# A change to a kernel

A Trainium2 kernel in Tile. Each change is traced through the code before it is run; then its result is given, and at the end why.

## The inputs

From the reference program:

~~~python
D_MODEL = 1024
BATCH = 1
SEQ = 512
DEPTH = 1
HG_HEADS = 4
HG_DK = 128
HG_DV = 128
HG_WIDTH = HG_HEADS * HG_DK
HG_CHUNK = 64
DA_HEADS = 4
DA_HEAD = 64
DA_VDIM = 2 * DA_HEAD
DA_QK_WIDTH = DA_HEADS * 2 * DA_HEAD
DA_WIDTH = DA_HEADS * DA_VDIM
Q_BLOCK = 128
ROPE_THETA = 10000.0
N_GROUPS = 4
EXPERTS_PER_GROUP = 8
N_EXPERTS = N_GROUPS * EXPERTS_PER_GROUP
TOP_K = 2
D_FF_EXPERT = 512
MOE_BLOCK = 128
EPS = 1e-6
IN_COLS = 4 * HG_WIDTH + 2 * DA_QK_WIDTH + DA_WIDTH + 2 * D_MODEL
N_MEM = 256
RMS_EPS = 1e-6
RW_HEADS = 8
RW_HEAD_DIM = 64
RW_WIDTH = RW_HEADS * RW_HEAD_DIM
RW_DECAY_LORA = 64
RW_AAA_LORA = 64
RW_GATE_LORA = 128
RW_GN_EPS = 64e-5
DSA_HEADS = 8
DSA_HEAD_DIM = 64
DSA_WIDTH = DSA_HEADS * DSA_HEAD_DIM
DSA_KV_RANK = 128
IDX_HEADS = 4
IDX_DIM = 64
IDX_TOPK_MAX = 256
X_HEADS = 4
X_HEAD_DIM = 256
X_WIDTH = X_HEADS * X_HEAD_DIM
N_EXPERTS_2 = N_GROUPS * EXPERTS_PER_GROUP
TOP_K_INNER = 2
D_EXPERT = 512
MOE_BLOCK_2 = 256
RW_COLS = sum(RW_SIZES)
def setup_inputs(seed=0):
    out = dict(first_inputs(seed))
    for name, value in second_inputs(seed + 1).items():
        if name != "x":
            out[name + "_2"] = value
    return out
def setup_inputs(seed=0):
    import zlib
    import numpy as np
    out = dict(_drawn_inputs(seed))
    spreads = {}
    factors = {'rw_w2_2': 5.525,
     'rw_a0_2': 3.102,
     'rw_k_k_2': 4.039,
     'rw_k_a_2': 3.235,
     'rw_ln_w_2': 3.67,
     'rw_ln_b_2': 5.35,
     'kv_norm_2': 5.374,
     'b_gate_2': 8.0,
     'norm_cross_2': 6.153,
     'norm_mem_2': 7.185,
     'b_router_g_2': 50.6,
     'b_router_e_2': 31.152,
     'norm_final_2': 7.755,
     'norm_ffn_2': 8.0}
    for name, (base, spread) in spreads.items():
        noise = np.random.default_rng([zlib.crc32(name.encode()), seed]).standard_normal(out[name].shape)
        drawn = base * np.exp(spread * noise) if base else spread * noise
        out[name] = jnp.asarray(drawn.astype(out[name].dtype))
    for name, factor in factors.items():
        out[name] = (out[name] * factor).astype(out[name].dtype)
    return out
~~~

## The kernel

This version passes the check below. Parts that the changes do not touch are left out, as marked.

~~~python
from contextlib import ExitStack
import math
import numpy as np
import concourse.bass as bass
import concourse.tile as tile
from concourse import mybir
import concourse._compat as _compat
def _quiet(msg, *args, **kwargs):
    pass
_compat.warn_once_per_call_stack = _quiet
_compat.log.warn_once_per_call_stack = _quiet
try:
    bass.log.warn_once_per_call_stack = _quiet
except Exception:
    pass
F32 = mybir.dt.float32
F32R = mybir.dt.float32r
BF = mybir.dt.bfloat16
I32 = mybir.dt.int32
U32 = mybir.dt.uint32
AF = mybir.ActivationFunctionType
ALU = mybir.AluOpType
AX = mybir.AxisListType
PSUM = bass.MemoryType.PSUM
T = 512
D = 1024
NEG = -1.0e30
def _slots(w, k0, n0):
    return w[k0 * 128:(k0 + 4) * 128, n0:n0 + 512].reshape(4, 128, 512).transpose(1, 0, 2).reshape(128, 2048)
def _blocks(w, n_list):
    return [_slots(w, k, n) for n in n_list for k in range(0, w.shape[0] // 128, 4)]
def _cols(v):
    return v.reshape(-1, 128).T
def _router(g, wg, we, bg, be):
    w = np.concatenate([g[wg][0], g[we][0]], axis=1)
    w = np.ascontiguousarray(w.reshape(8, 128, 36).transpose(1, 0, 2).reshape(128, 288))
    return w, np.concatenate([g[bg][0], g[be][0]]).reshape(1, 36)
def _experts(w1, w3, w2):
    out = np.empty((32, 6, 128, 4, 512), np.float32)
    for j, w in enumerate((w1, w3)):
        out[:, 2 * j:2 * j + 2] = w.reshape(32, 2, 4, 128, 512).transpose(0, 1, 3, 2, 4)
    out[:, 4:6] = w2.reshape(32, 4, 128, 2, 512).transpose(0, 3, 2, 1, 4)
    return out.reshape(32, 6, 128, 2048)
class Pack:
    def __init__(self):
        self.parts, self.at, self.n = [], {}, 0
    def add(self, name, a):
        self.at[name] = (self.n, a.shape[1])
        self.n += a.shape[1]
        self.parts.append(a)
    def array(self):
        return np.ascontiguousarray(np.concatenate(self.parts, axis=1), dtype=np.float32)
def prep(inp):
    g = {k: np.asarray(v) for k, v in inp.items()}
    A = {}
    A["x"] = np.ascontiguousarray(g["x"].reshape(4, 128, D))
    w = g["w_in"][0]
    order = [2048, 2560, 3072, 512, 0, 1024, 3584, 4096, 1536, 4608, 5120]
    s = _blocks(w, order)
    s += _blocks(g["w_branch_hg"][0], [0, 512])
    s += _blocks(g["w_branch_da"][0], [0, 512])
    s += _blocks(g["w_out"][0], [0, 512])
    A["wd1"] = np.stack(s)
    A["wr1"], A["br1"] = _router(g, "w_router_group", "w_router_expert", "b_router_group", "b_router_expert")
    A["wm1"] = _experts(g["w1"][0], g["w3"][0], g["w2"][0])
    p = Pack()
    p.add("norm_mix", _cols(g["norm_mix"][0]))
    p.add("hg_lb0", _cols(g["hg_lb"][0]))
    p.add("hg_lb1", _cols(g["hg_lb"][1]))
    p.add("hg_out_norm", _cols(g["hg_out_norm"][0]))
    p.add("da_out_norm", _cols(g["da_out_norm"][0]))
    p.add("norm_moe", _cols(g["norm_moe"][0]))
    A["cols1"] = p.array()
    qn, kn = g["da_q_norm"][0], g["da_k_norm"][0]
    sw = lambda v: np.concatenate([v[32:], v[:32]])
    A["rows1"] = np.concatenate([qn, kn, sw(qn), sw(kn), g["da_lambda"][0].reshape(-1)]).reshape(1, -1)
    w = g["w_in_2"][0]
    misc = np.concatenate([w[:, 1536:1792], w[:, 2432:2688]], axis=1)
    s = _blocks(misc, [0])
    ck = np.concatenate([w[:, 2688:2752], w[:, 2688:2752], w[:, 2304:2432], w[:, 2752:2756]], axis=1)
    ck = np.concatenate([ck, np.zeros((D, 252), np.float32)], axis=1)
    s += _blocks(ck, [0])
    s += _blocks(w, [1792, 0, 512, 1024])
    wpb = _blocks(g["w_proj_b_2"][0], [0, 512])
    s += _blocks(w, [2756, 3268, 3780, 4292])
    s += wpb
    s += _blocks(g["w_proj_a_2"][0], [0, 512])
    s += _blocks(g["w_out_2"][0], [0, 512])
    s += _blocks(g["w_ckv_2"][0], [0, 512, 1024, 1536])
    s += _blocks(g["w_cq_2"][0], [0, 512])
    s += _blocks(g["w_co_2"][0], [0, 512])
    A["wd2"] = np.stack(s)
    A["wr2"], A["br2"] = _router(g, "w_router_g_2", "w_router_e_2", "b_router_g_2", "b_router_e_2")
    if "w_e_gate_2" in g:
        A["wm2"] = _experts(g["w_e_gate_2"][0], g["w_e_up_2"][0], g["w_e_down_2"][0])
    p2 = Pack()
    for nm in ("norm_mix_2", "shift_mu_2", "rw_w0_2", "rw_a0_2", "rw_k_k_2", "rw_k_a_2", "rw_ln_w_2", "rw_ln_b_2",
               "b_gate_2", "norm_cross_2", "norm_mem_2", "norm_ffn_2"):
        p2.add(nm, _cols(g[nm][0]))
    p2.add("rw_r_k_2", _cols(g["rw_r_k_2"][0].reshape(-1)))
    A["cols2"] = p2.array()
    A["rows2"] = np.concatenate([g["kv_norm_2"][0], g["norm_final_2"]]).reshape(1, -1)
    A["mem"] = np.ascontiguousarray(g["mem_2"].reshape(2, 128, D))
    A["lora"] = np.concatenate([g["rw_w2_2"][0], g["rw_a2_2"][0]], axis=0)
    A["g2"] = np.ascontiguousarray(g["rw_g2_2"][0])
    wuk = g["w_uk_2"][0].transpose(1, 2, 0).reshape(4, 128, 128).transpose(1, 0, 2).reshape(128, 512)
    A["wukv"] = np.ascontiguousarray(np.concatenate([wuk, g["w_uv_2"][0].reshape(128, 512)], axis=1))
    pos = np.arange(T, dtype=np.float32)
    inv = (10000.0 ** (-np.arange(32, dtype=np.float32) / 32)).astype(np.float32)
    ang = pos[:, None] * inv[None, :]
    cs = np.cos(ang).astype(np.float32)
    sn = np.sin(ang).astype(np.float32)
    rope = np.concatenate([cs, cs, -sn, sn], axis=1)
    A["rope"] = np.ascontiguousarray(rope.reshape(4, 128, 128).transpose(1, 0, 2).reshape(128, 512))
    c = Pack()
    c.add("ident", np.eye(128, dtype=np.float32))
    i64 = np.arange(64)
    c.add("inc64", np.tile((i64[None, :] >= i64[:, None]).astype(np.float32), (2, 1)))
    c.add("reset", np.tile((np.arange(512) % 64 != 0).astype(np.float32)[None], (128, 1)))
    i = np.arange(128)
    c.add("negdiag", np.where(i[None, :] <= i[:, None], 0.0, NEG).astype(np.float32))
    cm = Pack()
    cm.add("iota", np.tile(np.arange(512, dtype=np.float32)[None], (128, 1)))
    cm.add("tri", (i[:, None] < i[None, :]).astype(np.float32))
    cm.add("pidx", i[:, None].astype(np.float32))
    cm.add("m64", np.tile(64.0 * np.arange(1, 8, dtype=np.float32)[None], (128, 1)))
    A["consts"] = c.array()
    A["constsm"] = cm.array()
    c2 = Pack()
    c2.add("bd64", np.kron(np.eye(2, dtype=np.float32), np.ones((64, 64), np.float32)))
    m = np.concatenate([i64[None, :] > i64[:, None], i64[None, :] >= i64[:, None]], axis=1).astype(np.float32)
    c2.add("mgram", np.tile(m, (2, 1)))
    A["consts2"] = c2.array()
    A["_at"] = {"cols1": p.at, "cols2": p2.at, "consts": c.at, "consts2": c2.at, "constsm": cm.at}
    return A
class Net:
    def __init__(self, tc, ins, out, at, dump=None):
        self.tc, self.nc, self.I, self.out, self.at = tc, tc.nc, ins, out, at
        self.dump = dump or {}
        self.es = ExitStack()
    def d(self, name, ap):
        if name in self.dump:
            self.nc.gpsimd.dma_start(self.dump[name], ap)
    def split(self, hi, lo, src, scale=None, lo_eng=None):
        self.nc.scalar.activation(hi, src, AF.Copy)
        (lo_eng or self.nc.vector).tensor_sub(lo, src, hi.bitcast(F32))
    def mm3(self, out, l, r, start, stop):
        nc = self.nc
        nc.tensor.matmul(out, l[0], r[0], start=start, stop=False)
        nc.tensor.matmul(out, l[0], r[1], start=False, stop=False)
        nc.tensor.matmul(out, l[1], r[0], start=False, stop=stop)
    def persistent(self, ring=2):
        tc, nc, es = self.tc, self.nc, self.es
        self.P = es.enter_context(tc.tile_pool(name="persist", bufs=1))
        self.ring = es.enter_context(tc.tile_pool(name="ring", bufs=ring))
        self.ps = es.enter_context(tc.tile_pool(name="ps", bufs=1, space=PSUM))
        P = self.P
        self.acc = P.tile([128, 4, D], F32, name="acc")
        n = sum(v[1] for v in self.at["consts"].values())
        self.cst = P.tile([128, n], F32, name="cst")
        self.dram = es.enter_context(tc.tile_pool(name="dram", bufs=1, space=bass.MemoryType.DRAM))
        self.eps = P.tile([128, 1], F32, name="eps")
        nc.vector.memset(self.eps, 1e-6)
    def c(self, name):
        o, n = self.at["consts"][name]
        return self.cst[:, o:o + n]
    def col(self, t, table, name):
        o, n = self.at[table][name]
        return t[:, o:o + n]
    def bank(self, tag, shape=(128, 512), bufs=1, dt=F32):
        return self.ps.tile(list(shape), dt, name="ps_" + tag, tag=tag, bufs=bufs)
    def _norm_tile(self, x, out, wk, junk=None):
        nc = self.nc
        ss = wk.tile([128, 2], F32, name="nrm_s", bufs=4)
        nc.scalar.activation(out if junk is None else junk, x, AF.Square, accum_out=ss[:, 0:1])
        nc.scalar.activation(ss[:, 1:2], ss[:, 0:1], AF.Sqrt, scale=1.0 / D, bias=self.eps)
        nc.vector.reciprocal(ss[:, 0:1], ss[:, 1:2])
        nc.vector.tensor_scalar(out, x, ss[:, 0:1], None, op0=ALU.mult)
    def _norm_tp(self, xs, gain, hi, lo):
        nc = self.nc
        banks = {}
        w = len(xs) * 128
        for t, x in enumerate(xs):
            for k in range(8):
                if t == 0:
                    banks[k] = self.bank("a", bufs=4) if k < 4 else self.bank("d%d" % (k - 4))
                nc.tensor.transpose(banks[k][:, t * 128:(t + 1) * 128], x[:, k * 128:(k + 1) * 128], self.c("ident"))
        for k in range(8):
            b = banks[k]
            nc.scalar.activation(hi[:, k, :w], b[:, :w], AF.Copy, scale=gain[:, k:k + 1])
            nc.vector.scalar_tensor_tensor(lo[:, k, :w], b[:, :w], gain[:, k:k + 1], hi[:, k, :w].bitcast(F32),
                                           op0=ALU.mult, op1=ALU.subtract)
    def wslot(self, src, pool=None):
        t = (pool or self.ring).tile([128, 4, 512], F32, name="wslot")
        self.nc.sync.dma_start(t, src.rearrange("p (k n) -> p k n", k=4))
        return t
    def plan(self, items, rings):
        assert not getattr(self, "todo", None) and not getattr(self, "ready", None)
        self.todo, self.ready, self.rings, self.turn = list(items), [], rings, 0
    def ahead(self, n, pool=None):
        while self.todo and len(self.ready) < n:
            p = pool or self.rings[self.turn % len(self.rings)]
            self.turn += 1
            self.ready.append(self.wslot(self.todo.pop(0), p))
    def next(self):
        self.ahead(1)
        return self.ready.pop(0)
    def dense(self, nk, act, mode, evac, wk, split_bufs=4, nt=4):
        nc = self.nc
        banks = [self.bank("d%d" % j) for j in range(4 if mode == "T" else nt)]
        for k in range(nk):
            if k % 4 == 0:
                raw = self.next()
            wh = wk.tile([128, 512], F32R, name="wh", bufs=split_bufs)
            wl = wk.tile([128, 512], F32R, name="wl", bufs=split_bufs)
            self.split(wh, wl, raw[:, k % 4, :])
            st, sp = k == 0, k == nk - 1
            ah, al = act[0][:, k, :], act[1][:, k, :]
            for j, b in enumerate(banks):
                c = slice(j * 128, (j + 1) * 128)
                if mode == "T":
                    self.mm3(b[:, :ah.shape[1]], (wh[:, c], wl[:, c]), (ah, al), st, sp)
                else:
                    self.mm3(b, (ah[:, c], al[:, c]), (wh, wl), st, sp)
        for j, b in enumerate(banks):
            evac(j, b)
    def dense1(self, before_out=None):
        tc, nc, I = self.tc, self.nc, self.I
        es = ExitStack()
        A = es.enter_context(tc.tile_pool(name="d1a", bufs=1))
        ex = ExitStack()
        B = ex.enter_context(tc.tile_pool(name="d1b", bufs=1, side="right"))
        wk = es.enter_context(tc.tile_pool(name="d1w", bufs=1))
        k4 = lambda shape: wk.tile(shape, F32, name="k4", bufs=3)
        k2 = lambda shape: wk.tile(shape, F32, name="k2", bufs=8)
        big = lambda tag, shape=(128, 4, 512), dt=F32: B.tile(list(shape), dt, name=tag, tag=tag)
        xin = big("C", (128, 4, D))
        for t in range(4):
            nc.sync.dma_start(xin[:, t, :], I["x"][t])
        nc.scalar.dma_start(self.cst, I["consts"])
        n = sum(v[1] for v in self.at["cols1"].values())
        cols = A.tile([128, n], F32, name="cols1")
        nc.scalar.dma_start(cols, I["cols1"])
        tmp = B.tile([128, 2048], F32, name="I", tag="I")
        rows = tmp[:, 0:512]
        r1 = I["rows1"]
        nc.gpsimd.dma_start(rows, bass.AP(tensor=r1.tensor, offset=r1.offset, ap=[[0, 128], [1, 512]]))
        rope = tmp[:, 512:1024].rearrange("p (t n) -> p t n", t=4)
        nc.gpsimd.dma_start(rope, I["rope"].rearrange("p (t n) -> p t n", t=4))
        col = lambda nm: self.col(cols, "cols1", nm)
        ident = self.c("ident")
        hT = [A.tile([128, 8, 512], F32R, name="hT%d" % i) for i in range(2)]
        for t in range(4):
            self._norm_tile(xin[:, t, :], xin[:, t, :], wk, junk=self.acc[:, t, :])
        self._norm_tp([xin[:, t, :] for t in range(4)], col("norm_mix"), hT[0], hT[1])
        raw = self.acc
        for i in range(2):
            self.dense(8, hT, "N",
                       lambda j, b, i=i: nc.scalar.activation(raw[:, j, i * 512:(i + 1) * 512], b, AF.Copy), wk)
        dv = big("B")
        self.dense(8, hT, "N", lambda j, b: nc.scalar.activation(dv[:, j, :], b, AF.Copy), wk)
        cc = tmp[:, 1024:1536].rearrange("p (t i d) -> p t i d", t=4, i=2)
        sx = tmp[:, 1536:2048].rearrange("p (t i d) -> p t i d", t=4, i=2)
        g4 = rows[:, 0:256].rearrange("p (s i d) -> p s i d", s=2, i=2)
        for i in range(2):
            nc.gpsimd.tensor_mul(cc[:, :, i, :], rope[:, :, 0:64], g4[:, 0, i][:, None, :].broadcast_to([128, 4, 64]))
            nc.gpsimd.tensor_mul(sx[:, :, i, :], rope[:, :, 64:128], g4[:, 1, i][:, None, :].broadcast_to([128, 4, 64]))
        lm = A.tile([128, 8], F32, name="lm")
        lt = k2([128, 2, 64])
        l4 = rows[:, 256:512].rearrange("p (a b d) -> p a b d", a=2, b=2)
        nc.vector.tensor_mul(lt, l4[:, :, 0, :], l4[:, :, 1, :])
        nc.vector.reduce_sum(lm[:, 0:2], lt, axis=AX.X)
        nc.scalar.activation(lm[:, 2:4], lm[:, 0:2], AF.Exp)
        nc.vector.tensor_sub(lm[:, 4:5], lm[:, 3:4], lm[:, 2:3])
        nc.vector.tensor_scalar(lm[:, 5:6], lm[:, 4:5], -(0.8 - 0.6 * math.exp(0.0)), None, op0=ALU.add)
        nlam = lm[:, 5:6]
        lb = A.tile([128, 4, 4], F32, name="lb")
        nc.vector.tensor_max(lb[:, 0, :], col("hg_lb0"), col("hg_lb1"))
        nc.vector.tensor_sub(lb[:, 1, :], col("hg_lb0"), lb[:, 0, :])
        nc.vector.tensor_sub(lb[:, 2, :], col("hg_lb1"), lb[:, 0, :])
        nc.scalar.activation(lb[:, 1:3, :], lb[:, 1:3, :], AF.Exp)
        nc.vector.tensor_add(lb[:, 0, :], lb[:, 1, :], lb[:, 2, :])
        nc.vector.reciprocal(lb[:, 3, :], lb[:, 0, :])
        nc.vector.tensor_mul(lb[:, 0, :], lb[:, 1, :], lb[:, 3, :])
        nc.vector.tensor_scalar(lb[:, 1, :], lb[:, 0, :], -0.5, 0.5, op0=ALU.mult, op1=ALU.add)
        nc.vector.tensor_add(lb[:, 2, :], lb[:, 0, :], lb[:, 1, :])
        gh = A.tile([128, 2], F32, name="gh")
        nc.vector.tensor_scalar(gh[:, 0:1], col("hg_out_norm"), 0.5, None, op0=ALU.mult)
        nc.vector.tensor_scalar(gh[:, 1:2], col("da_out_norm"), 1.0 - (0.8 - 0.6 * math.exp(0.0)), None, op0=ALU.mult)
        ones = A.tile([128, 128], F32, name="ones")
        nc.vector.memset(ones, 1.0)
        dgn = A.tile([128, 128], BF, name="dgn")
        nc.vector.tensor_copy(dgn, self.c("negdiag"))
        idb = A.tile([128, 128], BF, name="idb")
        nc.vector.tensor_copy(idb, ident)
        qkT = big("C", (128, 2, 4, 512))
        ss = A.tile([128, 4, 2, 8], F32, name="da_ss")
# ... lines 298 to 302 left out
        rr = A.tile([128, 4, 2, 8], F32, name="da_rr")
# ... lines 304 to 323 left out
        def out_norm(o, gcol):
            sq = k2([128, 512])
            nc.scalar.activation(sq, o, AF.Square)
            b = self.bank("a", bufs=4)
            nc.tensor.matmul(b, ones, sq, start=True, stop=True)
            r = k2([128, 512])
            nc.scalar.activation(sq, b, AF.Sqrt, scale=1.0 / 128, bias=self.eps)
            nc.vector.reciprocal(r, sq)
            nc.vector.scalar_tensor_tensor(sq, o, gcol, r, op0=ALU.mult, op1=ALU.mult)
            return sq
        yd = big("H", (128, 2, 4, 512), F32R)
        for h in range(4):
            aT = big("I")
            for i in range(4):
                n = (i + 1) * 128
                qs = slice(i * 128, n)
                st = wk.tile([128, 8], F32, name="da_st", bufs=4)
# ... lines 341 to 366 left out
            self.d("o_daT_%d" % h, od)
            self.split(yd[:, 0, h, :], yd[:, 1, h, :], out_norm(od, gh[:, 1:2]))
        th = big("D")
        self.dense(8, hT, "T", lambda j, b: nc.scalar.activation(th[:, j, :], b, AF.Tanh, scale=0.5), wk)
# ... lines 371 to 387 left out
        eend = A.tile([128, 4, 8], F32, name="eend")
# ... lines 389 to 408 left out
        S = wk.tile([128, 4, 128], F32, name="hgS", bufs=3)
        nc.vector.memset(S, 0.0)
        for m in range(4):
# ... lines 412 to 424 left out
            for p in range(2):
# ... lines 426 to 433 left out
                if 2 * m + p < 7:
# ... lines 435 to 437 left out
                    Sn = wk.tile([128, 4, 128], F32, name="hgS", bufs=3)
# ... lines 439 to 441 left out
                    S = Sn
        self.d("o_hgT", oT)
        gt = {}
        def gate(i, tag):
            gt[i] = av[:, (i - 2) * 2048:(i - 1) * 2048].rearrange("p (h t) -> p h t", h=4) if tag is None else big(tag)
            self.dense(8, hT, "T",
                       lambda j, b: nc.scalar.activation(gt[i][:, j, :], b, AF.Tanh, scale=0.5), wk)
# ... lines 449 to 451 left out
        on = {}
        def ev_og(j, b):
            s = k2([128, 512])
            nc.scalar.activation(s, b, AF.Tanh, scale=0.5)
            nc.vector.scalar_tensor_tensor(s, s, 1.0, b, op0=ALU.add, op1=ALU.mult)
            o = out_norm(oT[:, j, :], gh[:, 0:1])
            nc.gpsimd.tensor_mul(s, s, o)
            self.split(yh[:, 0, j, :], yh[:, 1, j, :], s)
        self.dense(8, hT, "T", ev_og, wk)
        gate(2, None)
        gate(3, None)
        mx = [A.tile([128, 8, 512], F32R, name="hT%d" % i, tag="hT%d" % i) for i in range(2)]
# ... lines 464 to 466 left out
            def ev_hg(j, b, i=i):
                nc.vector.scalar_tensor_tensor(m1[i][:, j, :], gt[i][:, j, :], 1.0, b, op0=ALU.add, op1=ALU.mult)
            self.dense(4, yhp, "T", ev_hg, wk)
        for i in range(2):
            def ev_da(j, b, i=i):
                c = 4 * i + j
                t = k2([128, 512])
                nc.vector.scalar_tensor_tensor(t, gt[2 + i][:, j, :], 1.0, b, op0=ALU.add, op1=ALU.mult)
                nc.gpsimd.tensor_add(t, t, m1[i][:, j, :])
                nc.scalar.activation(mx[0][:, c, :], t, AF.Copy, scale=0.5)
                nc.vector.scalar_tensor_tensor(mx[1][:, c, :], t, 0.5, mx[0][:, c, :].bitcast(F32),
                                               op0=ALU.mult, op1=ALU.subtract)
# ... lines 479 to 485 left out
            def ev_o(j, b, i=i):
                a = self.acc[:, j, i * 512:(i + 1) * 512]
                nc.vector.tensor_add(a, a, b)
            self.dense(8, mx, "N", ev_o, wk)
        es.close()
    def moe(self, W, wr_d, br_d, gain, pool_r, extra_at=8, n_ahead=8):
        tc, nc = self.tc, self.nc
        es = ExitStack()
        L = es.enter_context(tc.tile_pool(name="moe", bufs=1))
        acc = self.acc
        n = sum(v[1] for v in self.at["constsm"].values())
        cm = L.tile([128, n], F32, name="cm")
# ... lines 498 to 500 left out
        wr = L.tile([128, 8, 36], F32, name="wr")
        nc.gpsimd.dma_start(wr, wr_d.rearrange("p (k n) -> p k n", k=8))
        br = L.tile([128, 36], F32, name="br")
        nc.gpsimd.dma_start(br, bass.AP(tensor=br_d.tensor, offset=br_d.offset, ap=[[0, 128], [1, 36]]))
        tri = L.tile([128, 128], BF, name="tri")
        nc.vector.tensor_copy(tri, cget("tri"))
        oneb = L.tile([128, 128], BF, name="oneb")
        nc.vector.memset(oneb, 1.0)
        onec = L.tile([128, 2], F32, name="onec")
        nc.vector.memset(onec, 1.0)
        xgs = lambda: L.tile([128, 8, 256], F32, name="xg", bufs=2)
        xs = [L.tile([128, 4, D], F32R, name="xs%d" % i) for i in range(2)]
        rs = L.tile([128, 4, 3], F32, name="rs")
# ... lines 514 to 535 left out
        lg = L.tile([128, 4, 36], F32, name="lg")
        for t in range(4):
            nc.vector.scalar_tensor_tensor(lg[:, t, :], lps[:, t, :], rs[:, t, 2:3], br, op0=ALU.mult, op1=ALU.add)
        g8 = L.tile([128, 4, 8], F32, name="g8")
        nc.vector.memset(g8, -3.0e38)
        nc.vector.tensor_copy(g8[:, :, 0:4], lg[:, :, 0:4])
        mv = L.tile([128, 2, 4, 8], F32, name="mv")
        mi = L.tile([128, 2, 4, 8], U32, name="mi")
        mf = L.tile([128, 4, 4], F32, name="mf")
# ... lines 545 to 548 left out
        ge = L.tile([128, 4, 4], F32, name="ge")
        nc.vector.tensor_tensor(ge, lg[:, :, 0:4], mv[:, 0, :, 0:1].broadcast_to([128, 4, 4]), op=ALU.subtract)
        nc.scalar.activation(ge, ge, AF.Exp)
        gw = L.tile([128, 8, 4], F32, name="gw")
# ... lines 553 to 557 left out
        em = L.tile([128, 4, 32], F32, name="em")
# ... lines 559 to 565 left out
        G = L.tile([128, 4, 2], F32, name="G")
# ... lines 567 to 572 left out
        M = L.tile([128, 4, 2, 32], F32, name="M", tag="s1", bufs=2)
        nc.vector.tensor_tensor(M, iota[:, None, None, 0:32].broadcast_to([128, 4, 2, 32]),
                                mf[:, :, 0:2][:, :, :, None].broadcast_to([128, 4, 2, 32]), op=ALU.is_equal)
        C = L.tile([128, 4, 32], BF, name="C")
# ... lines 577 to 584 left out
        mt = L.tile([128, 4, 2, 32], F32, name="mt", tag="hidT", bufs=2)
        nc.vector.tensor_tensor(mt, M, rps[:, 0:4, None, :].broadcast_to([128, 4, 2, 32]), op=ALU.mult)
        rk = L.tile([128, 3, 4, 2], F32, name="rk")
        nc.vector.reduce_sum(rk[:, 0], mt, axis=AX.X)
        m64 = cget("m64")
        q7 = L.tile([128, 8, 7], F32, name="q7")
# ... lines 591 to 593 left out
        key = L.tile([128, 4, 2], F32, name="key")
        nc.vector.scalar_tensor_tensor(key, mf[:, :, 0:2], 64.0, rk[:, 0], op0=ALU.mult, op1=ALU.add)
        nc.vector.scalar_tensor_tensor(key, rk[:, 1], 1984.0, key, op0=ALU.mult, op1=ALU.add)
        ex = L.tile([128, 4, 32], F32, name="ex")
        e7 = L.tile([128, 32, 16], F32, name="e7", tag="S", bufs=2)
# ... lines 599 to 603 left out
        xt = L.tile([128, 4, 16], F32, name="xt")
# ... lines 605 to 615 left out
        exi = L.tile([128, 17], I32, name="exi")
# ... lines 617 to 619 left out
        gm = [L.tile([128, 4, 32], F32R, name="gm%d" % i) for i in range(2)]
        nc.vector.tensor_add(M[:, :, 0, :], mt[:, :, 0, :], mt[:, :, 1, :])
        self.split(gm[0], gm[1], M[:, :, 0, :])
        krow = L.tile([128, 2, 512], F32, name="krow")
        for j in range(2):
# ... lines 625 to 628 left out
        def gather(oh, n, xg):
            for k in range(8):
                b = self.bank("a", bufs=4)
                for t in range(4):
                    for i in range(2):
                        nc.tensor.matmul(b[:, :n], xs[i][:, t, k * 128:(k + 1) * 128], oh[:, t, :n],
                                         start=(t == 0 and i == 0), stop=(t == 3 and i == 1))
                if k % 2:
                    nc.scalar.activation(xg[:, k, :n], b[:, :n], AF.Copy, scale=gain[:, k:k + 1])
                else:
                    nc.vector.tensor_scalar(xg[:, k, :n], b[:, :n], gain[:, k:k + 1], None, op0=ALU.mult)
        def scat(sid):
            S = L.tile([128, 512], F32R, name="S", bufs=2)
            nc.vector.tensor_scalar(S, krow[:, 0, :], sid, None, op0=ALU.is_equal)
            nc.vector.scalar_tensor_tensor(S, krow[:, 1, :], sid, S.bitcast(F32), op0=ALU.is_equal, op1=ALU.add)
            return S
        def ffn(xg, c0, halves, gcol, S):
# ... lines 646 to 655 left out
            s1 = L.tile([128, 512], F32, name="s1", bufs=2)
# ... lines 657 to 661 left out
            hT = L.tile([128, 4, 128], F32, name="hidT", bufs=2)
            nc.scalar.activation(hT, b, AF.Copy)
            y = [L.tile([128, D], F32R, name="y%d" % i, bufs=2) for i in range(2)]
# ... lines 665 to 681 left out
        def extra():
            io = L.tile([128, 128], F32, name="x_io")
            nc.vector.memset(io, -1.0)
            sid = L.tile([128, 1], F32, name="x_sid")
            nc.vector.memset(sid, -1.0)
            n = nc.values_load(exi[0:1, 16:17], min_val=0, max_val=15)
            with tc.For_i(0, n):
# ... lines 689 to 691 left out
                oh = L.tile([128, 4, 256], F32R, name="oh", bufs=2)
                og = L.tile([128, 2, 128], F32, name="x_og")
# ... lines 694 to 703 left out
                gc = L.tile([128, 1], F32, name="gc", bufs=2)
# ... lines 705 to 708 left out
                def w(i):
                    if i not in ws:
                        ws[i] = self.wslot(W[e, i])
                    return ws[i]
# ... lines 713 to 719 left out
        for p in range(16):
# ... lines 721 to 723 left out
            if p % 2 == 0:
                kq = L.tile([128, 4, 2], F32, name="kq", bufs=2)
                nc.vector.tensor_scalar(kq, key, -128.0 * p, None, op0=ALU.add)
                oh = L.tile([128, 4, 256], F32R, name="oh", bufs=2)
# ... lines 728 to 739 left out
            gc = L.tile([128, 1], F32, name="gc", bufs=2)
            nc.vector.tensor_copy(gc[0:64], b[0:64, 0:1])
            nc.vector.tensor_copy(gc[64:128], b[64:128, 1:2])
            sid = L.tile([128, 1], F32, name="sid", bufs=2)
            nc.vector.tensor_scalar(sid, pidx, 128.0 * p, None, op0=ALU.add)
            S = scat(sid)
            ws = {}
            def half(e):
                def w(i):
                    while (i, e) not in ws:
                        n = len(ws)
                        ws[n // 2, n % 2] = self.next()
                    return ws[i, e]
                return w
            ffn(xg, c0, [half(0), half(1)], gc, S)
        es.close()
    def pairs(self, W):
        return [W[2 * p + e, i] for p in range(16) for i in range(6) for e in range(2)]
    def dense2(self):
        tc, nc, I = self.tc, self.nc, self.I
        es = ExitStack()
        A = es.enter_context(tc.tile_pool(name="d2a", bufs=1))
        wk = es.enter_context(tc.tile_pool(name="d2w", bufs=1))
        k2 = lambda shape, dt=F32: wk.tile(shape, dt, name="k2", bufs=6)
        big = lambda tag, shape=(128, 4, 512), dt=F32: A.tile(list(shape), dt, name=tag, tag=tag)
        ident = self.c("ident")
        n = sum(v[1] for v in self.at["cols2"].values())
        cols = A.tile([128, n], F32, name="cols2")
        nc.scalar.dma_start(cols, I["cols2"])
        col = lambda nm: self.col(cols, "cols2", nm)
        cst2 = A.tile([128, 256], F32, name="cst2")
# ... lines 771 to 775 left out
        g2w = A.tile([128, 512], F32, name="g2w")
# ... lines 777 to 784 left out
        hT = [A.tile([128, 8, 512], F32R, name="hT%d" % i, tag="hT%d" % i) for i in range(2)]
        xd = self.dram.tile([128, 4, D], F32, name="xd")
# ... lines 787 to 791 left out
        cc = A.tile([128, 40], F32, name="cc2")
# ... lines 793 to 796 left out
        nc.vector.tensor_scalar(ha0, col("rw_a0_2"), 0.5, None, op0=ALU.mult)
        nc.vector.tensor_scalar(oka, col("rw_k_a_2"), -1.0, 1.0, op0=ALU.mult, op1=ALU.add)
        hbg = A.tile([128, 16], F32, name="hbg")
        nc.vector.tensor_scalar(hbg, col("b_gate_2"), 0.5, None, op0=ALU.mult)
        dgn = X4[:, 1728:1792].bitcast(BF)
        nc.vector.tensor_copy(dgn, self.c("negdiag"))
        idb = X4[:, 1792:1856].bitcast(BF)
        nc.vector.tensor_copy(idb, ident)
        mu = col("shift_mu_2")
        def shifted(dst, b, j):
            nc.scalar.activation(dst, b, AF.Copy, scale=omu[:, j:j + 1])
            nc.vector.scalar_tensor_tensor(dst[:, 1:512], b[:, 0:511], mu[:, j:j + 1], dst[:, 1:512],
                                           op0=ALU.mult, op1=ALU.add)
        D1 = big("X2", (128, 4096))
        qT = D1[:, 0:2048].rearrange("p (h t) -> p h t", h=4)
        qix = D1[:, 2048:3072].rearrange("p (h t) -> p h t", h=2)
        kix = D1[:, 3072:3584]
        ckw = D1[:, 3584:4096].rearrange("p (t n) -> p t n", t=4)
        wix = A.tile([128, 4, 4], F32, name="wix")
        xl = A.tile([128, 2, 512], F32, name="xl")
        def ev_misc(j, b):
            if j < 2:
                shifted(xl[:, j, :], b, 12 + j)
            else:
                nc.scalar.activation(qix[:, j - 2, :], b, AF.Copy)
        self.dense(8, hT, "T", ev_misc, wk, split_bufs=3)
        bk = self.bank("d0")
        bc = [self.bank("d%d" % j, (128, 132)) for j in range(1, 4)] + [self.bank("a", (128, 132), bufs=4)]
        for k in range(8):
            if k % 4 == 0:
                raw = self.next()
            wh = wk.tile([128, 512], F32R, name="wh", bufs=3)
            wl = wk.tile([128, 512], F32R, name="wl", bufs=3)
            self.split(wh[:, 0:260], wl[:, 0:260], raw[:, k % 4, 0:260])
            st, sp = k == 0, k == 7
            self.mm3(bk, (wh[:, 0:128], wl[:, 0:128]), (hT[0][:, k, :], hT[1][:, k, :]), st, sp)
            for t in range(4):
                c = slice(t * 128, (t + 1) * 128)
                self.mm3(bc[t], (hT[0][:, k, c], hT[1][:, k, c]), (wh[:, 128:260], wl[:, 128:260]), st, sp)
        nc.scalar.activation(kix, bk, AF.Copy)
        for t in range(4):
            nc.scalar.activation(ckw[:, t, :], bc[t][:, 0:128], AF.Copy)
            nc.scalar.activation(wix[:, t, :], bc[t][:, 128:132], AF.Copy, scale=1.0 / 16)
        self.dense(8, hT, "T", lambda j, b: nc.scalar.activation(qT[:, j, :], b, AF.Copy), wk, split_bufs=3)
        rkv = [big("r"), big("k"), big("v")]
        for i in range(3):
            self.dense(8, hT, "T", lambda j, b, i=i: shifted(rkv[i][:, j, :], b, 4 * i + j), wk, split_bufs=3)
        rr, kr, vr = rkv
        cN = X4[:, 0:512].rearrange("p (t n) -> p t n", t=4)
        cT = X4[:, 512:1024]
        bias = X4[:, 1024:1600].bitcast(BF)
        cs = A.tile([128, 2, 4], F32, name="cs")
        sq = k2([128, 512])
        for t in range(4):
            nc.scalar.activation(sq[:, 0:128], ckw[:, t, :], AF.Square, accum_out=cs[:, 0, t:t + 1])
        nc.scalar.activation(cs[:, 0, :], cs[:, 0, :], AF.Sqrt, scale=1.0 / 128, bias=self.eps)
        nc.vector.reciprocal(cs[:, 1, :], cs[:, 0, :])
        for t in range(4):
            nc.vector.scalar_tensor_tensor(cN[:, t, :], ckw[:, t, :], cs[:, 1, t:t + 1], kvn, op0=ALU.mult, op1=ALU.mult)
        b = self.bank("a", bufs=4)
        for t in range(4):
            nc.tensor.transpose(b[:, t * 128:(t + 1) * 128], cN[:, t, :], ident)
        nc.scalar.activation(cT, b, AF.Copy)
        bo = {1: 0, 2: 256, 3: 640}
        for i in range(1, 4):
            n = (i + 1) * 128
            sc = k2([128, 512])
            for h in range(4):
                r = slice((h % 2) * 64, (h % 2) * 64 + 64)
                b = self.bank("a", bufs=4)
                nc.tensor.matmul(b[:, :n], qix[r, h // 2, i * 128:n], kix[r, :n], start=True, stop=True)
                rl = k2([128, 512])
                nc.scalar.activation(rl[:, :n], b[:, :n], AF.Relu)
                if h == 0:
                    nc.vector.tensor_scalar(sc[:, :n], rl[:, :n], wix[:, i, 0:1], 0.0, op0=ALU.mult, op1=ALU.add)
                else:
                    nc.vector.scalar_tensor_tensor(sc[:, :n], rl[:, :n], wix[:, i, h:h + 1], sc[:, :n],
                                                   op0=ALU.mult, op1=ALU.add)
            nc.vector.tensor_add(sc[:, i * 128:n], sc[:, i * 128:n], self.c("negdiag"))
            m8 = wk.tile([128, 8], F32, name="m8", bufs=2)
            for _ in range(16):
                nc.vector.max(m8, sc[:, :n])
                nc.vector.match_replace(sc[:, :n], m8, sc[:, :n], -3.0e38)
            nc.vector.tensor_scalar(bias[:, bo[i]:bo[i] + n], sc[:, :n], -2.0e38, NEG, op0=ALU.is_gt, op1=ALU.mult)
        yb = big("yb", (128, 2, 4, 512), F32R)
        yps = {}
        for h in range(8):
            r = slice((h % 2) * 64, (h % 2) * 64 + 64)
            b = self.bank("a", bufs=4)
            nc.tensor.matmul(b, wuk[r, h // 2, :], qT[r, h // 2, :], start=True, stop=True)
            ql = k2([128, 512])
            nc.scalar.activation(ql, b, AF.Copy, scale=0.125)
            pT = big("pT")
            for i in range(4):
                n = (i + 1) * 128
                qs = slice(i * 128, n)
                b = self.bank("a", bufs=4)
                nc.tensor.matmul(b[:, :n], ql[:, qs], cT[:, :n], start=True, stop=False)
                nc.tensor.matmul(b[:, :n], idb, dgn if i == 0 else bias[:, bo[i]:bo[i] + n], start=False, stop=True)
                st = wk.tile([128, 4], F32, name="st", bufs=4)
                nc.vector.reduce_max(st[:, 0:1], b[:, :n], axis=AX.X)
                nc.vector.tensor_scalar(st[:, 1:2], st[:, 0:1], -1.0, None, op0=ALU.mult)
                pe = k2([128, 512])
                nc.scalar.activation(pe[:, :n], b[:, :n], AF.Exp, bias=st[:, 1:2], accum_out=st[:, 2:3])
                nc.vector.reciprocal(st[:, 3:4], st[:, 2:3])
                nc.vector.tensor_scalar(pe[:, :n], pe[:, :n], st[:, 3:4], None, op0=ALU.mult)
                b = self.bank("a", bufs=4)
                for j in range(i + 1):
                    nc.tensor.transpose(b[:, j * 128:(j + 1) * 128], pe[:, j * 128:(j + 1) * 128], ident)
                nc.scalar.activation(pT[:, :i + 1, qs], b[:, :n].rearrange("p (j q) -> p j q", q=128), AF.Copy)
            b = self.bank("a", bufs=4)
            for j in range(4):
                nc.tensor.matmul(b[:, j * 128:], cN[:, j, :], pT[:, j, j * 128:], start=(j == 0), stop=(j == 3))
            ol = k2([128, 512])
            nc.scalar.activation(ol, b, AF.Copy)
            if h % 2 == 0:
                yps = self.bank("a", bufs=4)
            nc.tensor.matmul(yps[r, :], wuv[:, h * 64:(h + 1) * 64], ol, start=True, stop=True)
            if h % 2:
                self.split(yb[:, 0, h // 2, :], yb[:, 1, h // 2, :], yps)
        AR = self.acc.rearrange("p t n -> p (t n)").rearrange("p (q c s n) -> p q c s n", q=4, c=8, s=2)
        BK = big("X2", (128, 4, 8, 2, 64))
        v4 = lambda t: t.rearrange("p (c t) -> p c t", t=64)
        for p in range(4):
            sq = k2([128, 512])
            nc.scalar.activation(sq, kr[:, p, :], AF.Square, scale=col("rw_k_k_2")[:, p:p + 1])
            b = self.bank("a", bufs=4)
            nc.tensor.matmul(b, bd64, sq, start=True, stop=True)
            nc.scalar.activation(sq, b, AF.Sqrt)
            nc.vector.tensor_scalar(sq, sq, 1e-12, None, op0=ALU.max)
            rn = k2([128, 512])
            nc.vector.reciprocal(rn, sq)
            nc.vector.scalar_tensor_tensor(AR[:, p, :, 0, :], v4(kr[:, p, :]), col("rw_k_k_2")[:, p:p + 1], v4(rn),
                                           op0=ALU.mult, op1=ALU.mult)
        nc.scalar.activation(xl[0:64, 0, :], xl[0:64, 0, :], AF.Tanh)
        nc.scalar.activation(xl[:, 1, :], xl[:, 1, :], AF.Tanh, scale=0.5)
        nc.vector.tensor_scalar(xl[:, 1, :], xl[:, 1, :], 0.5, 0.5, op0=ALU.mult, op1=ALU.add)
        hc = -0.5 * math.exp(-0.5)
        Pc = A.tile([128, 4, 8], F32, name="Pc")
        Vt = big("X4")
        for p in range(4):
            pc = slice(p * 128, (p + 1) * 128)
            b = self.bank("a", bufs=4)
            nc.tensor.matmul(b, lora[0:64, pc], xl[0:64, 0, :], start=True, stop=True)
            ld = k2([128, 512])
            nc.scalar.activation(ld, b, AF.Tanh, scale=0.5, bias=hw0[:, p:p + 1])
            nc.vector.tensor_scalar(ld, ld, hc, hc, op0=ALU.mult, op1=ALU.add)
            b = self.bank("a", bufs=4)
            nc.tensor.matmul(b, lora[64:128, pc], xl[64:128, 0, :], start=True, stop=True)
            aa = k2([128, 512])
            nc.scalar.activation(aa, b, AF.Tanh, scale=0.5, bias=ha0[:, p:p + 1])
            nc.vector.tensor_scalar(aa, aa, 0.5, 0.5, op0=ALU.mult, op1=ALU.add)
            cum = k2([128, 512])
            nc.vector.tensor_tensor_scan(cum, self.c("reset"), ld, 0.0, op0=ALU.mult, op1=ALU.add)
            nc.vector.tensor_sub(ld, cum, ld)
            nc.scalar.activation(ld, ld, AF.Exp)
            kkn = AR[:, p, :, 0, :]
            nc.vector.tensor_tensor(BK[:, p, :, 0, :], kkn, v4(aa), op=ALU.mult)
            nc.vector.scalar_tensor_tensor(kkn, kkn, -1.0, v4(ld), op0=ALU.mult, op1=ALU.mult)
            e = k2([128, 512])
            nc.scalar.activation(e, cum, AF.Exp)
            nc.vector.tensor_copy(Pc[:, p, :], v4(e)[:, :, 63])
            nc.gpsimd.tensor_mul(AR[:, p, :, 1, :], v4(rr[:, p, :]), v4(e))
            nc.scalar.activation(cum, cum, AF.Exp, scale=-1.0)
            nc.vector.tensor_scalar(aa, aa, col("rw_k_a_2")[:, p:p + 1], oka[:, p:p + 1], op0=ALU.mult, op1=ALU.add)
            nc.vector.tensor_mul(aa, aa, kr[:, p, :])
            nc.gpsimd.tensor_mul(BK[:, p, :, 0, :], BK[:, p, :, 0, :], v4(cum))
            nc.vector.tensor_mul(BK[:, p, :, 1, :], v4(aa), v4(cum))
            nc.vector.scalar_tensor_tensor(aa, rr[:, p, :], col("rw_r_k_2")[:, p:p + 1], aa, op0=ALU.mult, op1=ALU.mult)
            b = self.bank("a", (128, 4, 128), bufs=4)
            for m in range(4):
                nc.tensor.transpose(b[:, m, :], vr[:, p, m * 128:(m + 1) * 128], ident)
            nc.scalar.activation(Vt[:, :, pc], b, AF.Copy)
            b = self.bank("a", bufs=4)
            nc.tensor.matmul(b, bd64, aa, start=True, stop=True)
            nc.vector.tensor_mul(vr[:, p, :], vr[:, p, :], b)
        GB = A.tile([128, 4, 8, 128], F32, name="hT0", tag="hT0")
        GK = A.tile([128, 4, 8, 128], F32, name="hT1", tag="hT1")
        sysd = self.dram.tile([128, 32, 32], F32, name="sysd")
        for m in range(4):
            for s, Gx in ((0, GB), (1, GK)):
                bs = [self.bank("a", (128, 4, 128), bufs=4) for _ in range(2)]
                for q in range(4):
                    for hp in range(2):
                        r = slice(hp * 64, hp * 64 + 64)
                        for u in range(2):
                            c = 2 * m + u
                            nc.tensor.matmul(bs[hp][u * 64:u * 64 + 64, q, :], BK[r, q, c, s, :],
                                             AR[r, q, c, :, :].rearrange("p s n -> p (s n)"), start=True, stop=True)
                for hp in range(2):
                    gv = Gx[:, m].rearrange("p (q e) n -> p q e n", e=2)[:, :, hp, :]
                    nc.vector.tensor_tensor(gv, bs[hp], mgram[:, None, :].broadcast_to([128, 4, 128]), op=ALU.mult)
        for u in range(2):
            for e in range(2):
                p0 = u * 64 + e * 32
                s0 = (u * 2 + e) * 32
                for m in range(4):
                    nc.sync.dma_start(sysd[s0 + m * 8:s0 + m * 8 + 8].rearrange("y s t -> s y t"),
                                      GB[p0:p0 + 32, m, :, e * 32:e * 32 + 32])
        BKt = [big("r"), big("k")]
        for p in range(4):
            for s in range(2):
                sp = k2([128, 512])
                nc.vector.tensor_tensor(v4(sp), BK[:, p, :, s, :], Pc[:, p, :, None].broadcast_to([128, 8, 64]), op=ALU.mult)
                b = self.bank("a", (128, 4, 128), bufs=4)
                for m in range(4):
                    nc.tensor.transpose(b[:, m, :], sp[:, m * 128:(m + 1) * 128], ident)
                nc.scalar.activation(BKt[s][:, :, p * 128:(p + 1) * 128], b, AF.Copy)
        LX = big("X2", (128, 3, 32, 32))
        Lsy, Xs = LX[:, 0], LX[:, 1:3]
        nc.sync.dma_start(Lsy, sysd)
        nc.vector.memset(Xs, 0.0)
        nc.vector.memset(Xs[:, 0].rearrange("p t s -> p (t s)")[:, 0:1024:33], 1.0)
        for u in range(31):
            tm = k2([128, 512])
            tv = tm[:, :(31 - u) * (u + 1)].rearrange("p (t s) -> p t s", s=u + 1)
            sh = [128, 31 - u, u + 1]
            nc.vector.tensor_tensor(tv, Lsy[:, u, u + 1:32, None].broadcast_to(sh),
                                    Xs[:, 0, u, None, 0:u + 1].broadcast_to(sh), op=ALU.mult)
            nc.vector.tensor_add(Xs[:, 0, u + 1:32, 0:u + 1], Xs[:, 0, u + 1:32, 0:u + 1], tv)
        nc.vector.tensor_copy(Xs[:, 1], Xs[:, 0].rearrange("p t s -> p s t"))
        xsd = self.dram.tile([128, 2, 32, 32], F32, name="xsd")
        nc.sync.dma_start(xsd, Xs)
        Zs = big("X2", (128, 2, 4, 8, 64))
        Zt, Z = Zs[:, 0], Zs[:, 1]
        nc.gpsimd.memset(Z, 0.0)
        for u in range(2):
            for e in range(2):
                p0 = u * 64 + e * 32
                s0 = (u * 2 + e) * 32
                for m in range(4):
                    for x, Zx in ((0, Zt), (1, Z)):
                        if x == 0 and e == 1:
                            continue
                        nc.sync.dma_start(Zx[p0:p0 + 32, m, :, e * 32:e * 32 + 32],
# ... lines 1032 to 1047 left out
        S = wk.tile([128, 4, 128], F32, name="rwS", bufs=2)
        nc.vector.memset(S, 0.0)
        for c in range(8):
# ... lines 1051 to 1060 left out
            R = k2([128, 8, 64])
# ... lines 1062 to 1065 left out
            U = k2([128, 8, 64])
# ... lines 1067 to 1078 left out
            if c < 7:
# ... lines 1080 to 1084 left out
                Sn = wk.tile([128, 4, 128], F32, name="rwS", bufs=2)
# ... lines 1086 to 1093 left out
                S = Sn
        ya = big("X2", (128, 2, 4, 512), F32R)
        e64 = A.tile([128, 1], F32, name="e64")
        nc.vector.memset(e64, 64e-5)
        for p in range(4):
# ... lines 1099 to 1113 left out
            self.d("y_a_%d" % p, rn)
            self.split(ya[:, 0, p, :], ya[:, 1, p, :], rn)
        gt = []
        for i in range(4):
            gt.append(big("gt%d" % i))
            self.dense(8, hT, "T", lambda j, b, i=i: nc.scalar.activation(
                gt[i][:, j, :], b, AF.Tanh, scale=0.5, bias=hbg[:, 4 * i + j:4 * i + j + 1]), wk, split_bufs=3)
        self.d("y_b", yb)
        m1 = [big("k"), big("v")]
        ybp, yap = (yb[:, 0], yb[:, 1]), (ya[:, 0], ya[:, 1])
        for i in range(2):
            def ev_b(j, b, i=i):
                nc.vector.scalar_tensor_tensor(m1[i][:, j, :], gt[2 + i][:, j, :], 1.0, b, op0=ALU.add, op1=ALU.mult)
            self.dense(4, ybp, "T", ev_b, wk, split_bufs=3)
        mx = [A.tile([128, 8, 512], F32R, name="hT%d" % i, tag="hT%d" % i) for i in range(2)]
        for i in range(2):
            def ev_a(j, b, i=i):
                c = 4 * i + j
                t = k2([128, 512])
                nc.vector.scalar_tensor_tensor(t, gt[i][:, j, :], 1.0, b, op0=ALU.add, op1=ALU.mult)
                nc.gpsimd.tensor_add(t, t, m1[i][:, j, :])
                nc.scalar.activation(mx[0][:, c, :], t, AF.Copy, scale=0.5)
                nc.vector.scalar_tensor_tensor(mx[1][:, c, :], t, 0.5, mx[0][:, c, :].bitcast(F32),
                                               op0=ALU.mult, op1=ALU.subtract)
# ... lines 1138 to 1140 left out
            def ev_o(j, b, i=i):
                a = self.acc[:, j, i * 512:(i + 1) * 512]
                nc.vector.tensor_add(a, a, b)
            self.dense(8, mx, "N", ev_o, wk, split_bufs=3)
        es.close()
    def cross(self):
        tc, nc, I = self.tc, self.nc, self.I
        es = ExitStack()
        A = es.enter_context(tc.tile_pool(name="xa", bufs=1))
        k2 = lambda shape: A.tile(shape, F32, name="k2", bufs=6)
        ident = self.c("ident")
        n = sum(v[1] for v in self.at["cols2"].values())
        cols = A.tile([128, n], F32, name="cols2")
        nc.scalar.dma_start(cols, I["cols2"])
        col = lambda nm: self.col(cols, "cols2", nm)
        mn = A.tile([128, 2, D], F32, name="mn", tag="mn")
        for t in range(2):
            nc.scalar.dma_start(mn[:, t, :], I["mem"][t])
        mT = [A.tile([128, 8, 256], F32R, name="mT%d" % i) for i in range(2)]
# ... lines 1160 to 1162 left out
        kT = A.tile([128, 8, 256], F32, name="kT")
        vM = A.tile([128, 2, D], F32, name="vM")
# ... lines 1165 to 1170 left out
        hT = [A.tile([128, 8, 512], F32R, name="hT%d" % i, tag="hT%d" % i) for i in range(2)]
        qx = A.tile([128, 8, 512], F32, name="qx")
# ... lines 1173 to 1176 left out
        qx = A.tile([128, 8, 512], F32, name="qx")
        for i in range(2):
            self.dense(8, hT, "T", lambda j, b, i=i: nc.scalar.activation(qx[:, 4 * i + j, :], b, AF.Copy), A, split_bufs=4)
        oT = [A.tile([128, 8, 512], F32R, name="hT%d" % i, tag="hT%d" % i) for i in range(2)]
        for h in range(4):
            pT = A.tile([128, 2, 512], F32, name="xpT", bufs=2)
            for i in range(4):
# ... lines 1184 to 1187 left out
                st = A.tile([128, 4], F32, name="st", bufs=4)
# ... lines 1189 to 1198 left out
            for d in range(2):
                b = self.bank("a", bufs=4)
                for m in range(2):
                    nc.tensor.matmul(b, vM[:, m, (2 * h + d) * 128:(2 * h + d + 1) * 128], pT[:, m, :],
                                     start=(m == 0), stop=(m == 1))
                self.split(oT[0][:, 2 * h + d, :], oT[1][:, 2 * h + d, :], b)
        for i in range(2):
            def ev_o(j, b, i=i):
                a = self.acc[:, j, i * 512:(i + 1) * 512]
                nc.vector.tensor_add(a, a, b)
            self.dense(8, oT, "N", ev_o, A, split_bufs=4)
        es.close()
    def final(self):
        tc, nc, I = self.tc, self.nc, self.I
        with tc.tile_pool(name="fin", bufs=1) as A:
            gf = A.tile([128, D], F32, name="gf")
            r2 = I["rows2"]
            nc.gpsimd.dma_start(gf, bass.AP(tensor=r2.tensor, offset=r2.offset + 128, ap=[[0, 128], [1, D]]))
            for t in range(4):
                y = A.tile([128, D], F32, name="y", bufs=2)
                ss = A.tile([128, 2], F32, name="fs", bufs=4)
# ... lines 1220 to 1225 left out
def net(tc, I, out, at, dump=None):
    N = Net(tc, I, out, at, dump)
# ... lines 1228 to 1232 left out
    def before_out():
        r2.append(es.enter_context(tc.tile_pool(name="ring2", bufs=9, side="right")))
# ... lines 1235 to 1237 left out
    with tc.tile_pool(name="g1", bufs=1) as gp:
        o, n = at["cols1"]["norm_moe"]
        g = gp.tile([128, 8], F32, name="g")
# ... lines 1241 to 1247 left out
    r2 = es.enter_context(tc.tile_pool(name="ring2", bufs=5, side="right"))
    N.cross()
    N.d("h2", N.acc)
    r3 = es.enter_context(tc.tile_pool(name="ring3", bufs=4, side="right"))
    N.plan(N.pairs(I["wm2"]), [N.ring] * 2 + [r2] * 5 + [r3] * 4)
    with tc.tile_pool(name="g2", bufs=1) as gp:
        o, n = at["cols2"]["norm_ffn_2"]
        g = gp.tile([128, 8], F32, name="g")
# ... lines 1256 to 1261 left out
_NAMES = ["x", "wd1", "wr1", "br1", "wm1", "cols1", "rows1", "rope", "consts", "constsm", "consts2",
          "wd2", "wr2", "br2", "wm2", "cols2", "rows2", "mem", "lora", "g2", "wukv"]
def kernel(**inputs):
    import concourse.bacc as _bacc
    from concourse.bass_utils import run_bass_kernel_spmd as _run
    A = prep(inputs)
    at = A.pop("_at")
    nc = _bacc.Bacc("TRN2", target_bir_lowering=False, num_devices=1)
    I = {}
    arrays = {}
    for name in _NAMES:
        a = np.ascontiguousarray(A[name])
        arrays["in_%s_dram" % name] = a
        I[name] = nc.dram_tensor("in_%s_dram" % name, a.shape, mybir.dt.from_np(a.dtype), kind="ExternalInput").ap()
    out = nc.dram_tensor("out_0_dram", (4, 128, D), F32, kind="ExternalOutput").ap()
# ... lines 1277 to 1281 left out
~~~

## The check

Each version is built for the chip and then run in the instruction-level simulator with its race detector on. The run must end, and the outputs must be finite and agree with the reference within bounds. A version can fail by a data race, a semaphore race, a deadlock, NaN or inf, wrong values, a read of memory that it has not written, or a refusal by the build. The simulator fills memory that was never written with NaN and refuses most reads of bytes that still belong to an earlier tile. Tile gives a tile its slot at its first write; tiles of one tag take their slots in the order in which the code first writes them, while other ready work may be reordered; a deadlock over slots is found when the kernel is built.

## Change 1, to the kernel above

~~~diff
--- before.py
+++ after.py
@@ -168,6 +168,9 @@
         o, n = self.at[table][name]
         return t[:, o:o + n]
     def bank(self, tag, shape=(128, 512), bufs=1, dt=F32):
+        if tag == "a":
+            self.nbank = (getattr(self, "nbank", -1) + 1) % 4
+            tag, bufs = "a%d" % self.nbank, 1
         return self.ps.tile(list(shape), dt, name="ps_" + tag, tag=tag, bufs=bufs)
     def _norm_tile(self, x, out, wk, junk=None):
         nc = self.nc
~~~

### Trace

1. The diff has one hunk, in `Net.bank`. When `tag == "a"`, a counter `nbank` steps 0,1,2,3,0,… across the whole build. The tag becomes `"a0"`…`"a3"` and `bufs` becomes 1, overriding the callers' `bufs=4`. Other tags (`d0`…`d3`) are unchanged. Only PSUM pool `ps` is touched; no shapes, operands or explicit semaphores change.

2. Space. Before: tag `a` has 4 slots of one bank, and `d0`–`d3` have one each, so 8 banks. After: `a0`–`a3` have one slot each, plus `d0`–`d3`, again 8. The Trainium skill's PSUM page gives 8 banks of 2 KiB per partition, so the total fits exactly. The shapes (128,512), (128,132) and (128,4,128) are at most 2048 bytes per partition. Unprinted lines could name other tags, but the sum over `a` is unchanged. Closed.

3. The counter. `getattr(self, "nbank", -1) + 1` gives 0 on the first call, and `% 4` keeps it within 0..3. It is Python state at trace time, so a body traced once inside `tc.For_i` gets fixed tags. No name is undefined.

4. What does the change do to slot choice? With one tag of 4 slots, a new tile can take any slot that has been released, so one long-lived tile leaves three to circulate. With four tags of one slot, call number c must use tag c mod 4, and has to wait for the tile of call c−4 whatever else is free. The question for each use is therefore whether any `a` tile stays live across four later `a` calls that its own last access depends on.

5. `_norm_tp`: at `t == 0`, `k` = 0..3 takes four consecutive calls, hence four distinct tags. All four are held until the evacuation loop, and no further `a` call falls in between. It closes: the activation and `scalar_tensor_tensor` on `b` are the last accesses, and neither needs another `a` bank.

6. `out_norm`: one call, a matmul, then `nc.scalar.activation(sq, b, AF.Sqrt, ...)`. The tile is finished before the next call needs its tag. The Gram loop in `dense2` takes `bs` in pairs and consumes both at once with `tensor_tensor(gv, bs[hp], ...)`. `gather` takes one per `k` and evacuates it in the same trip. These close.

7. The `bc` list in `dense2`: `[self.bank("a", (128, 132), bufs=4)]` is one call. It is live over 8 `k` trips that only draw `wh`/`wl` and `self.next()`, with no further `a` call before `ckw`/`wix` are evacuated. Closed.

8. The head loop in `dense2` (`for h in range(8)`). Calls on `h` = 0: one for `ql`, two per `i` over four trips (scores, transposes), one for `ol`, then `yps = self.bank("a", bufs=4)`. That is 1+8+1+1 = 11. Let `yps` be call Y, with tag r = Y mod 4. Its first write is `nc.tensor.matmul(yps[r, :], wuv[...], ol, ...)` at `h` = 0, so it takes slot r then.

9. On `h` = 1 no new `yps` is made. Calls: `ql` bank Y+1; `i` = 0 scores Y+2; `i` = 0 transposes Y+3; `i` = 1 scores Y+4. Now (Y+4) mod 4 = r, the only slot of that tag, still held by `yps`. Does `yps` finish first? Its remaining accesses are the `h` = 1 matmul into the upper 64 partitions and `self.split(yb[:, 0, h // 2, :], ..., yps)` under `if h % 2`. Its release depends on all accessors.

10. The `h` = 1 `yps` matmul reads `ol`. That `ol` is the evacuation of a bank filled from `pT[:, j, j * 128:]` for j = 0..3. `pT` column block `i` = 1 comes from `pe`, which comes from the `i` = 1 score bank, call Y+4. So Y+4 waits for the release of `yps`, and that release waits for Y+4. Can reordering break it? No: these are data dependencies, and tag r has no second slot. The old form needed only three circulating slots beside `yps`, with at most a few tiles live, so it had no such cycle.

11. The same cycle recurs for heads 2/3, 4/5 and 6/7, whatever value r has. The state loops of `dense2` and the attention of `dense1` are partly left out and are not guessed at.

12. Weighing: space, shapes and operand legality hold, and no unordered access was found. The slot cycle at `yps` is certain on every schedule and independent of the counter's phase. The forecast is that the build stops on a slot deadlock, before any simulated value exists.

Verdict before the run: it deadlocks (chance of passing: 3 in 100).

### Result

The version deadlocked.

~~~text
DeadlockException: Deadlock detected!
Tile rwS_9438 (needed by I-9439, InstMemset from kernel.py::1089) is waiting for a slot of tag 'rwS' (without tag= or offset=, a tile's tag is its name) of pool 'd2w' (bufs=2); all of that tag's slots are held by rwS_9298, rwS_9367.
Tile ps_a3_8027 (needed by I-8028, InstMatmult from kernel.py::897) is waiting for a slot of tag 'a3' of pool 'ps' (bufs=1); all of that tag's slots are held by ps_a3_8007.
Tile wslot_10417 (needed by I-10418, InstDMACopy from kernel.py::198) is waiting for a slot of tag 'wslot' (without tag= or offset=, a tile's tag is its name) of pool 'ring' (bufs=2); all of that tag's slots are held by wslot_10275, wslot_10341.
Tile gt2_10129 (needed by I-10266, InstActivation from kernel.py::1122) is waiting for a slot of tag 'gt2' (without tag= or offset=, a tile's tag is its name) of pool 'd2a' (bufs=1); all of that tag's slots are held by gt2_6762.
Tile ps_d0_10271 (needed by I-10281, InstMatmult from kernel.py::149) is waiting for a slot of tag 'd0' of pool 'ps' (bufs=1); all of that tag's slots are held by ps_d0_10130.
Tile ps_d1_10272 (needed by I-10284, InstMatmult from kernel.py::149) is waiting for a slot of tag 'd1' of pool 'ps' (bufs=1); all of that tag's slots are held by ps_d1_10131.
Tile ps_d2_10273 (needed by I-10287, InstMatmult from kernel.py::149) is waiting for a slot of tag 'd2' of pool 'ps' (bufs=1); all of that tag's slots are held by ps_d2_10132.
Tile ps_d3_10274 (needed by I-10290, InstMatmult from kernel.py::149) is waiting for a slot of tag 'd3' of pool 'ps' (bufs=1); all of that tag's slots are held by ps_d3_10133.
Tile wh_10325 (needed by I-10327, InstActivation from kernel.py::145) is waiting for a slot of tag 'wh' (without tag= or offset=, a tile's tag is its name) of pool 'd2w' (bufs=3); all of that tag's slots are held by wh_10277, wh_10293, wh_10309.
If the tiles on a line above must be live at the same time, raise bufs= for their tag or give some of them another tag.
[cut]
~~~

## Trying a fix

Steps 8 to 10 found this fault. The held `ps_a3_8007` is the even head's `yps`. The waiting `ps_a3_8027`, needed by I-8028 at line 897, is the next head's `i = 1` score bank. The `rwS_9438`, `wslot_10417` and `gt2_10129` lines report other waits, and the message is cut.

~~~diff
--- before.py
+++ after.py
@@ -914,5 +914,5 @@
             nc.scalar.activation(ol, b, AF.Copy)
             if h % 2 == 0:
-                yps = self.bank("a", bufs=4)
+                yps = self.bank("d%d" % (h // 2))
             nc.tensor.matmul(yps[r, :], wuv[:, h * 64:(h + 1) * 64], ol, start=True, stop=True)
             if h % 2:
~~~

Each head pair's `yps` now holds one of `d0` to `d3`, idle between the `rkv` and gate projections in code order, so no later `a` call in the pair waits on it. Earlier `d` tiles do not need `yps`, and later gates can wait for it. The pool stays at 8 banks and the other banks keep rotating. The main risk is a long-lived `a` bank in the unprinted state loop of `dense2`, which the first deadlock may have hidden. Chance of passing: 77 in 100.

The patched version passed the check.

The run confirms that the slot cycle is gone and that no second fault appears; it proves nothing of a chip, where the patched version was not run. The patch cures the fault: `yps` leaves the rotation. A gate projection's bank now comes after the head pair that uses the same `d` tag, since tiles of one tag are first written in code order. "Idle between" rests partly on left-out lines. One tag, `d0`, should also serve, with the pairs taking turns.

## Why change 1 failed

Tile returns a slot only after every accessor of its tile, so a tile must not share a one-slot tag with a later tile that its own last access needs. The rule comes from how Tile allocates slots, and the build enforces it. Before the change, `bufs=4` under one tag let the odd head's banks use the three slots beside `yps`.

On a chip. The build stops while the instructions are being ordered, so no program exists and nothing reaches a chip.

The trace in hindsight. The cause was reached. Steps 8 to 10 decided it, and they hold. The recount agrees: 11 calls on an even head, 10 on an odd one, and a distance of four whatever the counter's phase.

The result settles that reordering does not break the cycle. Which head pair the message caught is not printed; the first is likely. Step 11 left the partly unprinted loops open; the pass of the patched version shows that they close under its rotation. No second fault appeared.

To carry over. When a tag with several slots is split into one-slot tags taken in rotation, find each tile held across other calls of that tag and count the calls until its turn returns. If the tile's last access depends on that call, or on any later one that takes the same tag, the build deadlocks.
